# A change to a kernel

A Trainium2 kernel in raw Bass. Each change is traced through the code before it is run; then its result is given, and at the end why.

## The inputs

From the reference program:

~~~python
D_MODEL = 1024
BATCH = 1
SEQ = 256
DEPTH = 2
CTX_LEN = 256
GRID_W = 64
HEAD_DIM = 64
ATTN_WIDTH = D_MODEL // 2
SGU_WIDTH = D_MODEL // 4
FOURIER_WIDTH = D_MODEL // 4
MIX_WIDTH = ATTN_WIDTH + SGU_WIDTH + FOURIER_WIDTH
N_Q_HEADS = ATTN_WIDTH // HEAD_DIM
N_KV_HEADS = N_Q_HEADS // 4
KV_WIDTH = N_KV_HEADS * HEAD_DIM
SGU_HEAD_DIM = 64
N_SGU_HEADS = SGU_WIDTH // SGU_HEAD_DIM
FOURIER_GROUP_DIM = 64
N_FOURIER_GROUPS = FOURIER_WIDTH // FOURIER_GROUP_DIM
IN_WIDTH = ATTN_WIDTH + 2 * KV_WIDTH + 2 * SGU_WIDTH + FOURIER_WIDTH
Q_END = ATTN_WIDTH
K_END = Q_END + KV_WIDTH
V_END = K_END + KV_WIDTH
U_END = V_END + SGU_WIDTH
G_END = U_END + SGU_WIDTH
WINDOW = 128
BLOCK = 128
CHUNK = 128
D_FF = 4 * D_MODEL
ROPE_THETA = 10000.0
EPS = 1e-6
NEG_INF = -1e30
DEPTH_2 = 1
PLE_DIM = 256
LRU_WIDTH = D_MODEL
LRU_BLOCKS = 8
LRU_BLOCK = LRU_WIDTH // LRU_BLOCKS
CONV_WIDTH = 4
LRU_C = 8.0
LRU_A_MIN = 0.9
LRU_A_MAX = 0.999
GLA_HEADS = 4
GLA_RANK = 16
GLA_TAU = 16.0
def setup_inputs(seed=0):
    out = dict(first_inputs(seed))
    for name, value in second_inputs(seed + 1).items():
        if name != "x":
            out[name + "_2"] = value
    return out
def setup_inputs(seed=0):
    import zlib
    import numpy as np
    out = dict(_drawn_inputs(seed))
    spreads = {}
    factors = {'sink': 8.0,
     'b_sgu': 7.235,
     'g_sgu': 36.945,
     'ln2_g_2': 8.696,
     'ln2_b_2': 8.138,
     'w_ple_gate_2': 23.648,
     'b_ple_gate_2': 200.0,
     'p_2': 5.972,
     'w_ple_2': 5.931}
    for name, (base, spread) in spreads.items():
        noise = np.random.default_rng([zlib.crc32(name.encode()), seed]).standard_normal(out[name].shape)
        drawn = base * np.exp(spread * noise) if base else spread * noise
        out[name] = __import__('jax').numpy.asarray(drawn.astype(out[name].dtype))
    for name, factor in factors.items():
        out[name] = (out[name] * factor).astype(out[name].dtype)
    return out
~~~

## The kernel

This version passes the check below. Parts that the changes do not touch are left out, as marked.

~~~python
import math
from contextlib import ExitStack
import numpy as np
import concourse.bass as bass
from concourse import mybir
from concourse.alu_op_type import AluOpType as ALU
F32 = mybir.dt.float32
ACT = mybir.ActivationFunctionType
AX = mybir.AxisListType
NEXP = 32
CW = 4096
X, C = 0, 1
# ... lines 13 to 26 left out
        at, table = 0, {}
# ... lines 28 to 36 left out
        self.n, self.m, self.at, self.pool, self.turn, self.shut = [0] * 8, [0] * 8, {}, list(pool), 0, set()
# ... lines 38 to 44 left out
        self.at[key] = (b, self.n[b], self.m[b])
# ... lines 46 to 50 left out
        self.at[key] = (b, self.n[b], self.m[b])
# ... lines 52 to 54 left out
        self.at[key] = (b, self.n[b], self.m[b])
# ... lines 56 to 69 left out
        self.order, self.slot, self.nth, self.count, self.end, self.now, self.before = [], {}, {}, [0] * 8, {}, {}, {}
# ... lines 71 to 76 left out
class Steps:
    def __init__(self, sem):
        self.sem, self.n = sem, 0
    def up(self, ins):
        self.n += 1
        ins.then_inc(self.sem, 1)
def build(nc, A, out):
    (T1, W1), (T2, W2) = smalls()
    ctx = ExitStack()
    with ctx:
        def sb(name, w, p=128):
            return ctx.enter_context(nc.sbuf_tensor(name, [p, w], F32))
        def sem(name):
            return ctx.enter_context(nc.semaphore("s_" + name))
        SM1 = sb("SM1", max(W1, W2))
        XS_ = sb("XS", 4096)
        HN_ = sb("HN", 4096)
        CAT_ = sb("CAT", 4096)
        BIG = sb("BIG", 16384)
        RG = sb("RG", 3 * CW)
        STAT = sb("STAT", 512 * 3)
        MISC = sb("MISC", 1100)
        HOLD = sb("HOLD", 1024)
        MODT = sb("MODT", 96 * 2 + 16 * 6)
        BD = sb("BDN", 1024, 32)
        FLAG = ctx.enter_context(nc.sbuf_tensor("FLAG", [1, 40], mybir.dt.int32))
        PS = ctx.enter_context(nc.psum_tensor("PS", [128, 4096], F32))
        banks = [PS[:, 512 * i:512 * i + 512] for i in range(8)]
        def view(t, off, *dims):
            w = int(np.prod(dims))
            a = t[:, off:off + w]
            if len(dims) == 2:
                a = a.rearrange("p (a b) -> p a b", a=dims[0])
            elif len(dims) == 3:
                a = a.rearrange("p (a b c) -> p a b c", a=dims[0], b=dims[1])
            return a
        def s1(n, *dims):
            o, w = T1[n]
            return view(SM1, o, *(dims or (w,)))
        def s2(n, *dims):
            o, w = T2[n]
            return view(SM1, o, *(dims or (w,)))
        def ring(s):
            if s < 3:
                return RG[:, s * CW:(s + 1) * CW]
            if s < 7:
                return BIG[:, (s - 3) * CW:(s - 2) * CW]
# ... lines 124 to 126 left out
        s_full = [sem(f"full{i}") for i in range(8)]
        s_free = [sem(f"free{i}") for i in range(8)]
        s_landed = [sem(f"landed{i}") for i in range(8)]
        s_used = sem("used")
        s_cc, s_sm, s_in, s_sm2, s_sm3, s_out = (sem(n) for n in ("cc", "sm", "in", "sm2", "sm3", "out"))
        s_const, s_mod, s_coef, s_kz = (sem(n) for n in ("const", "mod", "coef", "kz"))
        s_sil, s_sq, s_psq, s_root = (sem(n) for n in ("sil", "sq", "psq", "root"))
        s_nrm, s_hn, s_x = (sem(n) for n in ("nrm", "hn", "x"))
        s_rq, s_rk, s_vss, s_vrt, s_vh, s_sg = (sem(n) for n in ("rq", "rk", "vss", "vrt", "vh", "sg"))
        s_mx, s_es, s_ex, s_pn = (sem(n) for n in ("mx", "es", "ex", "pn"))
        s_mt, s_ffh, s_sum = sem("mt"), sem("ffh"), sem("sum")
        s_ws, s_ws3, s_as, s_as3, s_pair, s_p1, s_hid, s_pq = (
            sem(n) for n in ("ws", "ws3", "as", "as3", "pair", "p1", "hid", "pq"))
        s_dve, s_act, s_pool = sem("dve"), sem("act"), sem("pool")
        XS = XS_[:, :].rearrange("p (k t) -> p k t", k=8)
        HN = HN_[:, :].rearrange("p (k t) -> p k t", k=8)
        CAT = CAT_[:, :].rearrange("p (k t) -> p k t", k=8)
        ones = MISC[:, 0:128]
# ... lines 145 to 147 left out
        SV = MISC[:, 662:1100]
        SILP = HOLD[:, 0:256].rearrange("p (k s) -> p k s", s=32)
        SILK = SM1[:, W1:W1 + 256]
        ROW = view(SM1, W1 + 256, 2, 512)
        FFH = view(BIG, 0, 32, 512)
        Q = [view(BIG, 1024 * s, 4, 256) for s in range(2)]
        KZ = view(BIG, 2048, 2, 512)
        V = view(BIG, 3072, 4, 128)
        U = [view(BIG, 3584 + 512 * s, 2, 256) for s in range(2)]
        GV = [view(BIG, 4608 + 512 * s, 2, 256) for s in range(2)]
        FT = [view(BIG, 5632 + 512 * s, 2, 256) for s in range(2)]
        GF = view(BIG, 6656, 2, 2, 256)
        P = view(BIG, 7680, 2, 2, 512)
        PT = view(BIG, 9728, 2, 2, 512)
        YM = [view(BIG, 14336 - 2560 * s, 8, 256) for s in range(2)]
        TMPB = [YM[s][:, 0:2, :].rearrange("p a b -> p (a b)") for s in range(2)]
        TMPA = view(BIG, 13824, 256)
        KR = view(BIG, 14080, 256)
# ... lines 166 to 198 left out
        WS1 = [view(CAT_, 3072 + 512 * i, 4, 128) for i in range(2)]
        WS2 = [view(SM1, o + 512 * i, 4, 128) for i in range(2)]
        WS4 = [view(STAT, 256 + 768 * i, 4, 128) for i in range(2)]
        AS1, AS2, AS4 = (view(CAT_, 1024 * i, 4, 256) for i in range(3))
        AS3 = HN[:, 0:4, 256:512]
        P1_, QS, QS7 = (HOLD[:, 256 * i:256 * i + 256] for i in range(3))
        def blocks(u):
            if u < UP:
                key, k, at, n = ("w_ff1", 0, 1 + u // 2), 4, 256 * (u % 2), 512
                k0 = 0
            else:
                key, k, at, n = ("w_ff2", 0, (u - UP) // 2), 8, 0, 256
                k0 = 4 * (u % 2)
            w = ring(R.slot[key]).rearrange("p (k n) -> p k n", n=n)
            return key, [w[:, k * half + k0:k * half + k0 + 4, at + 128 * row:at + 128 * row + 128]
# ... lines 214 to 217 left out
        def pair_sums(p):
            return [(view(HN_, 1024 * (p % 3), 4, 256) if p >= 16 else view(CAT_, 1024 * (1, 0, 2)[p % 3], 4, 256))[:, i, :]
# ... lines 220 to 232 left out
        def stat(s, slot):
            return STAT[:, 768 * s + 256 * slot:768 * s + 256 * slot + 256]
        XAP = view(BIG, 0, 8, 260)
        XA = view(BIG, 2080, 8, 256)
        R_ = view(BIG, 4128, 8, 256)
        S_ = view(BIG, 6176, 8, 256)
        I_ = view(BIG, 8224, 8, 256)
        Q2 = view(BIG, 10272, 4, 256)
        K2 = view(BIG, 11296, 4, 256)
        V2 = view(BIG, 12320, 2, 1024)
        LG = view(BIG, 14368, 4, 256)
        GLR = view(BIG, 15392, 256)
# ... lines 245 to 248 left out
        SIDE = XS[:, :, 256:512]
        YA, GA = S_, SIDE
        G4, A4 = view(HN_, 0, 4, 256), view(HN_, 1024, 4, 256)
# ... lines 252 to 256 left out
        PW = own(HN, 1)
        ID2 = MODT[:, 0:128]
        AL = 2.0 ** 0.25
        s_xz, s_xa, s_lab, s_lco, s_lth, s_la, s_lmu, s_lrt, s_ya = (
            sem(n) for n in ("xz", "xa", "lab", "lco", "lth", "la", "lmu", "lrt", "ya"))
        s_gl, s_lg, s_pga, s_pma, s_pmb = (sem(n) for n in ("gl", "lg", "pga", "pma", "pmb"))
        s_dec, s_et, s_qk, s_st, s_yb, s_ym = (sem(n) for n in ("dec", "et", "qk", "st", "yb", "ym"))
        s_zc, s_zn, s_h1 = (sem(n) for n in ("zc", "zn", "h1"))
        s_rmx, s_rex, s_gts, s_msk, s_flag = (sem(n) for n in ("rmx", "rex", "gts", "msk", "flag"))
        GATES = (("ga", 2), ("ma", 10), ("go", 8), ("mb", 12))
        BIASES = 24
        LGT = SV[:, 0:64].rearrange("p (a e) -> p a e", a=2)
        POS = SV[:, 0:64].rearrange("p (a e) -> p a e", a=2)
        MSK = SV[:, 128:192].rearrange("p (a e) -> p a e", a=2)
        TM = SV[:, 192:256].rearrange("p (a e) -> p a e", a=2)
        GTE = SV[:, 256:320].rearrange("p (a e) -> p a e", a=2)
        EQ = SV[:, 320:384].rearrange("p (a e) -> p a e", a=2)
        M8 = SV[:, 384:400].rearrange("p (a e) -> p a e", a=2)
        c4b = SV[:, 400:408].rearrange("p (a e) -> p a e", a=2)
        GTT = STAT[0:32, 1024:1280]
        IOTA, IOTA2, TRI, ONE1 = HOLD[:, 256:384], HOLD[:, 384:512], HOLD[:, 768:896], onet[:, 0:128]
# ... lines 278 to 284 left out
        AV = CAT_[:, 0:1024]
        AVT = CAT_[:, 1024:2048]
        YV = CAT_[:, 2048:3072]
        XT = CAT_[:, 2560:3072]
        SEL = CAT_[:, 3072:3328].rearrange("p (a s) -> p a s", a=2)
        SELG = CAT_[:, 3328:3584].rearrange("p (a s) -> p a s", a=2)
        SCT = STAT[:, 1280:1536]
        G1_, S1_ = (view(STAT, 512 * i, 2, 256) for i in range(2))
# ... lines 293 to 298 stand in the diff
            sem(n) for n in ("sel", "selg", "gh", "sgm", "av", "scat", "more", "mcopy"))
        s_dfull = [sem(f"dfull{i}") for i in range(8)]
        s_dfree = [sem(f"dfree{i}") for i in range(8)]
        s_dsg, s_dact = (sem(n) for n in ("dsg", "dact"))
# ... lines 303 to 310 stand in the diff
        @block.tensor
        def _(pe):
            def take(key, quiet=False):
                b = F.take(key, quiet)
                if F.n[b] > 1:
                    pe.wait_ge(s_free[b], F.n[b] - 1)
                return b
            def read_out(key):
# ... lines 319 to 349 left out
            def mean(key, ks, src, w):
                b = take(("ms",) + key)
# ... lines 352 to 355 left out
            def mean_summed(key, ks, src, w):
                b = take(("ms",) + key)
# ... lines 358 to 363 left out
            def mean_post(kind, l, s):
                key = ("p" + kind[0], l, s)
                total, last = (6, 0) if (kind, l) == ("ff", 0) else (0, 7)
                b = take(("ms",) + key)
                pe.wait_ge(s_sum, SUM[key] + 1)
                pe.matmul(banks[b][:, 0:256], ones, own(HN, s)[:, total, :], start=True, stop=False)
                pe.wait_ge(s_psq, psq(kind, l, s, 7))
                pe.matmul(banks[b][:, 0:256], ones, own(HN, s)[:, last, :], start=False, stop=True).then_inc(s_full[b], 1)
            def w_in(l, s, i):
                N = own(HN, s)
# ... lines 374 to 472 left out
            def merge(part, l, s):
                mean_summed((part, l, s), PARTS[part], own(HN, s), o512 if part == "mA" else o256)
# ... lines 475 to 483 left out
            def ff1(l, s, c, n):
                w = chunk(("w_ff1", l, c), ("h", l, X, 4 * c + 3)).rearrange("p (k n) -> p k n", k=8)
                b = take(("h", l, s, 4 * c + n))
                for k in range(8):
                    if c + n == 0:
                        pe.wait_ge(s_hn, NORM["ff", l, s] + k + 1)
                    m = pe.matmul(banks[b][:, 0:256], w[:, k, 128 * n:128 * n + 128], own(HN, s)[:, k, :], start=k == 0, stop=k == 7)
# ... lines 491 to 517 left out
            def down_unit(u):
# ... lines 519 to 527 left out
                for i in range(4):
                    p = 4 * (u - UP) + i
                    first, last = p % 16 == 0, p % 16 == 15
                    k1, k2, made = pair_tiles(p)
# ... lines 532 to 875 left out
            def upright(b):
                for i in range(4):
                    m = pe.transpose(banks[b][:, 128 * i:128 * i + 128], XT[:, 128 * i:128 * i + 128], ID2)
# ... lines 879 to 887 left out
            def activated(ex, half, wd):
                b = take(("at", ex, half))
                pe.wait_ge(s_av, 4 * ex + 2 * half + 2)
                for i in range(wd // 128):
                    c, hh = (2 * half + i // 2, i % 2) if wd == 512 else (2 * half + i, 0)
                    m = pe.transpose(banks[b][:, i * 128:i * 128 + 128], AV[:, c * 256 + hh * 128:c * 256 + hh * 128 + 128], ID2)
# ... lines 894 to 899 left out
            def expert(ex, broad):
# ... lines 901 to 921 left out
                for c in range(4):
                    if c % 2 == 0:
                        for q in c, c + 1:
                            b = take(("up", ex, q), quiet=True)
                            rows = slice(32 * q, 32 * q + 32)
                            onehot = ID2[rows, 32 * q + ex:32 * q + ex + 1].broadcast_to([32, cap])
# ... lines 928 to 943 left out
                for tt in range(2):
                    m = pe.transpose(banks[b][:, tt * 128:tt * 128 + 128], SELG[:, tt, :], ID2)
# ... lines 946 to 977 left out
            def dense(ex):
                b = dense_take(("gb", ex))
                selw = ID2[0:32, ex:ex + 1].broadcast_to([32, 128])
                pe.matmul(banks[b][:, 0:256], selw, GTT, start=True, stop=True).then_inc(s_dfull[b], 1)
                for c in range(4):
                    w = expert_chunk(ex, c)
                    for j in range(2):
                        b = dense_take(("g", ex, 2 * c + j))
                        for k in range(8):
                            m = pe.matmul(banks[b][:, 0:256], w[:, k, j * 256:j * 256 + 128], HN[:, k, 0:256], start=k == 0, stop=k == 7)
                        m.then_inc(s_dfull[b], 1)
                        b = dense_take(("u", ex, 2 * c + j), quiet=j == 1)
                        for k in range(8):
                            m = pe.matmul(banks[b][:, 0:256], w[:, k, j * 256 + 128:j * 256 + 256], HN[:, k, 0:256], start=k == 0, stop=k == 7)
# ... lines 992 to 1017 left out
            with nc.body("pe_sparse", valid_engines=[mybir.EngineType.PE]):
# ... lines 1019 to 1029 left out
                pe.sem_inc(s_join, 1)
# ... lines 1031 to 1033 left out
            def end_take(key):
                b = FZ.take(key)
                if FZ.n[b] > 1:
                    pe.wait_ge(s_zfree[b], FZ.n[b] - 1)
                return b
            FZ.turn = 4
            b = end_take(("mu",))
            for k in range(8):
# ... lines 1042 to 1063 stand in the diff
                with nc.body(f"pe_broad{ex}", parent=at, valid_engines=[mybir.EngineType.PE]):
                    expert(ex, True)
                    pe.br(f"pe_next{ex}").branch_hint(hints[ex, "out"])
            with nc.body("pe_dense", parent=fork, valid_engines=[mybir.EngineType.PE]):
                for b in range(4, 8):
                    pe.wait_ge(s_free[b], taken[b])
                for d in range(8):
                    pe.matmul(accap(d), BD[0:32, d * 128:d * 128 + 128], GTT, start=d % 2 == 0, stop=False, skip_group_check=True)
# ... lines 1072 to 1074 left out
                pe.sem_inc(s_join, 1)
                pe.br("pe_end")
        @block.scalar
        def _(act):
# ... lines 1079 to 1086 left out
            def evac(dst, key, fn=ACT.Copy, part=slice(0, 256), rows=slice(0, 128), bias=None, scale=None):
                b = full(key)
                if bias is not None:
                    i = act.activation(dst, banks[b][rows, part], fn, bias=bias)
                elif scale is not None:
                    i = act.activation(dst, banks[b][rows, part], fn, scale=scale)
# ... lines 1093 to 1100 left out
            def squares(l, s, kind):
                for k in range(8):
# ... lines 1103 to 1106 left out
                    act.activation(own(HN, s)[:, k, :], own(XS, s)[:, k, :], ACT.Square).then_inc(s_sq, 1)
            def merge_squares(part, l, s):
                for i, k in enumerate(PARTS[part]):
# ... lines 1110 to 1115 left out
                    act.activation(own(HN, s)[:, k, :], own(CAT, s)[:, k, :], ACT.Square).then_inc(s_sq, 1)
            def root(key, s=0, slot=0):
                freed(("ms",) + key)
                S.up(act.activation(stat(s, slot), HOLD[:, 256 * s:256 * s + 256], ACT.Ln))
                act.wait_ge(s_act, S.n)
                act.activation(stat(s, slot), stat(s, slot), ACT.Exp, scale=-0.5).then_inc(s_root, 1)
            def log_exp():
                act.preload_act_table_set("natural_log_exp_and_others")
            def shifted(kind, l, s):
# ... lines 1125 to 1127 left out
                for k in range(8):
                    act.wait_ge(s_nrm, NORM[kind, l, s] + k + 1)
                    n = own(HN, s)[:, k, :]
                    act.activation(n, n, ACT.Identity, bias=mod(l)[:, 8 * part + k, s:s + 1]).then_inc(s_hn, 1)
            def projected(l, s, i):
# ... lines 1133 to 1138 left out
                elif i == 4:
                    b = full(key)
                    act.activation(KZ[0:64, 0, ks], banks[b][0:64, 0:256], ACT.Copy)
                    act.activation(KZ[64:128, 1, ks], banks[b][64:128, 0:256], ACT.Copy).then_inc(s_free[b], 1)
# ... lines 1143 to 1150 left out
            def value_roots(l, s):
                act.wait_ge(s_vss, MIX[l, s] + 1)
                S.up(act.activation(SV[:, 32:40], SV[:, 16:24], ACT.Ln))
                act.wait_ge(s_act, S.n)
                act.activation(SV[:, 48:56], SV[:, 32:40], ACT.Exp, scale=-0.5).then_inc(s_vrt, 1)
# ... lines 1156 to 1161 left out
            def exponentials(l, s, i):
                wd = 512 if s == X else 256
                if i < 8:
# ... lines 1165 to 1169 left out
                    for hf in range(2):
                        b = full(("s", l, s, i, hf))
                        act.activation(P[:, par, hf, 0:wd], banks[b][:, 0:wd], ACT.Exp, bias=mx[:, hf:hf + 1], scale=0.125,
# ... lines 1173 to 1183 left out
            def joined(l, s, n):
                evac(YM[s][:, n, :], ("y", l, s, n))
                freed(("y", l, s, n))
                act.activation(own(HN, s)[:, n, :], YM[s][:, n, :], ACT.Square).then_inc(s_psq, 1)
# ... lines 1188 to 1192 left out
            def mlp_out(l, s, d):
                evac(own(CAT, s)[:, d, :], ("o2", l, s, d))
                freed(("o2", l, s, d))
                if l:
                    act.activation(own(HN, s)[:, d, :], own(CAT, s)[:, d, :], ACT.Square).then_inc(s_psq, 1)
# ... lines 1198 to 1207 left out
            def down_squares(s, d):
# ... lines 1209 to 1211 left out
                act.activation(own(HN, s)[:, at, :], own(CAT, s)[:, d, :], ACT.Square).then_inc(s_psq, 1)
            def down_sums(q):
# ... lines 1214 to 1216 left out
                act.activation(P1_, banks[b][:, 0:256], ACT.Copy).then_inc(s_p1, 1)
# ... lines 1218 to 1227 left out
            act.activation(SILK, HOLD[:, 0:256], ACT.Copy).then_inc(s_sil, 1)
# ... lines 1229 to 1371 left out
            act.dma_start(ID2, A["ident"]).then_inc(s_sm2, 16)
            def lru_gates(k):
                evac(R_[:, k, :], ("lr", k), ACT.Sigmoid, bias=s2("lru_b_r")[:, k:k + 1])
                evac(I_[:, k, :], ("li", k), ACT.Sigmoid, bias=s2("lru_b_i")[:, k:k + 1])
            for k in range(8):
                evac(XAP[:, k, 3:259], ("xa", k))
            c0, c1, c2, c3, c4 = (SV[:, 64 + 8 * i:72 + 8 * i] for i in range(5))
            act.wait_ge(s_sm2, 48)
            S.up(act.activation(c0, s2("lam"), ACT.Abs))
            act.wait_ge(s_act, S.n)
            act.activation(c0, c0, ACT.Exp, scale=-1.0).then_inc(s_lab, 1)
            evac(GLR[0:16, :], ("glr",), rows=slice(0, 16))
            def decays(h):
# ... lines 1385 to 1388 left out
                act.activation(ET, ET, ACT.Exp, scale=-1.0).then_inc(s_et, 1)
            for n in range(4):
                evac(Q2[:, n, :], ("q2", n), scale=128.0 ** -0.5)
                if n == 1:
# ... lines 1393 to 1396 left out
                    S.up(act.activation(A4, A4, ACT.Exp, scale=-1.0))
                    act.wait_ge(s_act, S.n)
                    act.activation(A4, A4, ACT.Ln, bias=1.0).then_inc(s_gl, 1)
# ... lines 1400 to 1406 left out
            for k in range(8):
                b, n, m = F.at[("lr", k)]
                act.wait_ge(s_free[b], n)
                act.activation(S_[:, k, :], R_[:, k, :], ACT.Tanh, scale=c4[:, k:k + 1]).then_inc(s_lth, 1)
            for k in range(8):
                act.activation(R_[:, k, :], R_[:, k, :], ACT.Exp, scale=c3[:, k:k + 1]).then_inc(s_la, 1)
# ... lines 1413 to 1418 left out
            for g, (name, c0_) in enumerate(GATES):
                for k in range(8):
                    if name == "ga":
                        evac(SIDE[:, k, :], (name, k), ACT.Gelu_apprx_tanh)
                    elif name == "ma":
                        act.wait_ge(s_ya, k + 1)
                        evac(XAP[:, k, 0:256], (name, k), ACT.Sigmoid)
                    elif name == "go":
                        act.wait_ge(s_pga, k + 1)
                        evac(SIDE[:, k, :], (name, k), ACT.Silu)
                    else:
                        act.wait_ge(s_pma, k + 1)
                        evac(XAP[:, k, 0:256], (name, k), ACT.Sigmoid)
# ... lines 1432 to 1443 left out
            for k in range(4):
                evac(PW[:, k, :], ("pw", k))
            for k in range(8):
                act.wait_ge(s_zc, k + 1)
                act.activation(SIDE[:, k, :], XS[:, k, 0:256], ACT.Square).then_inc(s_sq, 1)
            log_exp()
            root(("ln1",))
            for k in range(4, 8):
                evac(PW[:, k, :], ("pw", k))
            for k in range(8):
                act.wait_ge(s_zn, k + 1)
                act.activation(HN[:, k, 0:256], XS[:, k, 0:256], ACT.Identity, bias=s2("ln1_b")[:, k:k + 1]).then_inc(s_h1, 1)
            act.wait_ge(s_rmx, 1)
            for tt in range(2):
                act.activation(TM[:, tt, :], LGT[:, tt, :], ACT.Exp, bias=c4b[:, tt, 2:3]).then_inc(s_rex, 1)
# ... lines 1459 to 1465 left out
            def gathered(ex):
                evac(XT, ("xt", ex), part=slice(0, 512))
                b = full(("xg", ex))
                act.activation(XG[ex % 2][:, :, 0:64].rearrange("p (h i) s -> p h i s", h=2),
                               banks[b][:, :].rearrange("p (i h s) -> p h i s", i=4, h=2), ACT.Copy).then_inc(s_free[b], 1)
            def expert(ex, broad):
# ... lines 1472 to 1479 left out
                for c in range(4):
                    gh, sg = (v[:, c % 2, 0:128 * sides].rearrange("p (h n) -> p h n", h=sides) for v in (G1_, S1_))
                    act.wait_ge(s_gh, 4 * ex + c + 1)
                    act.activation(sg, gh, ACT.Sigmoid, scale=1.702).then_inc(s_sgm, 1)
                if ex + 1 < NEXP:
                    gathered(ex + 1)
                for c in range(2):
                    b, n, m = F.at["dn", ex, c]
                    act.wait_ge(s_used, 6 * ex + 5 + c)
                    act.activation(YV[:, c * wd:c * wd + wd], banks[b][:, 0:wd], ACT.Copy).then_inc(s_free[b], 1)
            def dense(ex):
# ... lines 1491 to 1494 left out
                act.activation(GBC[:, ex % 2, :], banks[b][:, 0:256], ACT.Copy).then_inc(s_dfree[b], 1)
                for f in range(8):
                    b, n, m = FG.at["g", ex, f]
                    act.wait_ge(s_dfree[b], n)
                    act.activation(SG[:, f % 2, :], GH[:, f % 2, :], ACT.Sigmoid, scale=1.702).then_inc(s_dsg, 1)
# ... lines 1500 to 1506 left out
            with nc.body("act_sparse", valid_engines=[mybir.EngineType.Activation]):
# ... lines 1508 to 1512 left out
                        jump.branch_hint(hints[ex])
                    with nc.body(f"act_narrow{ex}", valid_engines=[mybir.EngineType.Activation]):
                        expert(ex, False)
                        act.br(f"act_next{ex}")
                    nc.switch_bb(f"act_next{ex}")
                act.wait_ge(s_scat, NEXP)
                act.sem_inc(s_join, 1)
# ... lines 1520 to 1527 stand in the diff
            act.activation(stat(0, 0), HOLD[:, 0:256], ACT.Sqrt).then_inc(s_zrt, 1)
# ... lines 1529 to 1538 stand in the diff
                    act.br(f"act_next{ex}").branch_hint(hints[ex, "out"])
            with nc.body("act_dense", parent=fork, valid_engines=[mybir.EngineType.Activation]):
                for ex in range(NEXP):
                    dense(ex)
                act.wait_ge(s_dsg, 8 * NEXP)
                act.sem_inc(s_join, 1)
                act.br("act_end")
        @block.vector
        def _(dve):
# ... lines 1548 to 1555 left out
            def step(ins):
                D.up(ins)
                dve.wait_ge(D.sem, D.n)
            def turned(l, c):
# ... lines 1560 to 1562 left out
                bias = s1(f"b_ada{l}")[:, 4 * c:4 * c + 4].rearrange("p (j o) -> p j o", o=1).broadcast_to([128, 4, 2])
# ... lines 1564 to 1567 left out
                dve.tensor_tensor(mod(l)[:, 4 * c:4 * c + 4, :], sums, bias, ALU.add).then_inc(s_mod, 1)
# ... lines 1569 to 1572 left out
            def mean_read(key, eps, s=0):
                b = full(("ms",) + key)
                dve.tensor_scalar(HOLD[:, 256 * s:256 * s + 256], banks[b][:, 0:256], eps, None, ALU.add).then_inc(s_free[b], 1)
            def refined(key, s=0, slot=0):
                r, me, tm = stat(s, slot), HOLD[:, 256 * s:256 * s + 256], HOLD[:, 512 + 256 * s:768 + 256 * s]
                dve.wait_ge(s_root, ROOT[key] + 1)
                step(dve.tensor_tensor(tm, r, r, ALU.mult))
                step(dve.scalar_tensor_tensor(tm, tm, -0.5, me, ALU.mult, ALU.mult))
                step(dve.scalar_tensor_tensor(r, tm, 1.5, r, ALU.add, ALU.mult))
# ... lines 1582 to 1585 left out
            def prenorm(kind, l, s):
# ... lines 1587 to 1589 left out
                for k in range(8):
                    dve.scalar_tensor_tensor(own(HN, s)[:, k, :], own(XS, s)[:, k, :], coef(l, i)[:, k, s:s + 1], r,
                                             ALU.mult, ALU.mult).then_inc(s_nrm, 1)
            def post(kind, l, s):
# ... lines 1594 to 1598 left out
                for k in range(9):
                    if k < 8:
                        D.up(dve.scalar_tensor_tensor(Y[:, k, :], Y[:, k, :], coef(l, i)[:, k, s:s + 1], r, ALU.mult, ALU.mult))
                    if k:
                        dve.wait_ge(s_dve, first + k)
                        x = own(XS, s)[:, k - 1, :]
# ... lines 1605 to 1619 left out
            def value_norm(l, s):
# ... lines 1621 to 1625 left out
                step(dve.tensor_reduce(SV[:, 0:8], sq, AX.X, ALU.add))
                dve.tensor_scalar(SV[:, 16:24], SV[:, 0:8], 1.0 / 64, 1e-6, ALU.mult, ALU.add).then_inc(s_vss, 1)
                dve.wait_ge(s_vrt, MIX[l, s] + 1)
                r, tm = SV[:, 48:56], SV[:, 56:64]
                step(dve.tensor_tensor(tm, r, r, ALU.mult))
                step(dve.scalar_tensor_tensor(tm, tm, -0.5, SV[:, 16:24], ALU.mult, ALU.mult))
                step(dve.scalar_tensor_tensor(r, tm, 1.5, r, ALU.add, ALU.mult))
                rb = SV[:, 48:56].rearrange("p (a o) -> p a o", o=1).broadcast_to([128, 8, 64])
# ... lines 1634 to 1636 left out
            def gated(l, s):
                for j in range(2):
                    b = full(("sg", l, s, j))
                    cj = own(CAT, s)[:, 4 + j, :]
                    bias = s1(f"b_sgu{l}", 2, 128)[:, j:j + 1, :].broadcast_to([128, 2, 128])
                    dve.tensor_tensor(cj.rearrange("p (a t) -> p a t", t=128), banks[b][:, 0:256].rearrange("p (a t) -> p a t", t=128),
                                      bias, ALU.add).then_inc(s_free[b], 1)
# ... lines 1644 to 1682 left out
            def weight_sums(u):
# ... lines 1684 to 1692 left out
                dve.tensor_tensor(WS2[i], WS1[i], wa1, ALU.subtract).then_inc(s_ws, 1)
                dve.wait_ge(s_ws, 3 * u + 2)
                dve.tensor_tensor(WS4[i], wa2, WS2[i], ALU.subtract).then_inc(s_ws, 1)
            def half_sums():
                x1, x2, c1, c2 = (own(HN, s)[:, 4 * half:4 * half + 4, :] for s in (X, C) for half in range(2))
                dve.wait_ge(s_hn, NORM["ff", 0, X] + 8)
                dve.tensor_tensor(AS1, c1, x1, ALU.subtract).then_inc(s_as, 1)
                dve.wait_ge(s_as, 1)
                dve.tensor_tensor(AS2, c2, AS1, ALU.subtract).then_inc(s_as, 1)
                dve.wait_ge(s_as, 2)
                dve.tensor_tensor(AS4, x2, AS2, ALU.subtract).then_inc(s_as, 1)
                full(("h", 0, C, 3))
                dve.tensor_tensor(AS3, c2, c1, ALU.subtract).then_inc(s_as, 1)
            def pair_sum(p):
                k1, k2, made = pair_tiles(p)
# ... lines 1708 to 1719 left out
                dve.tensor_tensor(a4, x[:, k2, :], a2, ALU.subtract).then_inc(s_as, 1)
# ... lines 1721 to 1764 left out
            dve.memset(HOLD[:, 0:256], 0.0).then_inc(s_const, 1)
            dve.memset(ones, 1.0 / 1024).then_inc(s_const, 1)
# ... lines 1767 to 1916 left out
            for h in range(4):
                b = full(("lz", h))
                dve.tensor_scalar(G4[:, h, :], banks[b][:, 0:256], s2("gla_b")[:, h:h + 1], None, ALU.add).then_inc(s_free[b], 1)
# ... lines 1920 to 1999 left out
            for g, (name, c0_) in enumerate(GATES):
                for k in range(8):
                    freed((name, k))
                    if name == "ga":
                        dve.tensor_tensor(YA[:, k, :], YA[:, k, :], SIDE[:, k, :], ALU.mult).then_inc(s_pga, 1)
# ... lines 2005 to 2007 left out
                    elif name == "mb":
                        dve.tensor_tensor(SIDE[:, k, :], SIDE[:, k, :], XAP[:, k, 0:256], ALU.mult).then_inc(s_pmb, 1)
# ... lines 2010 to 2017 left out
                    if k == 7:
                        r = rstd(("gla", g), 1e-5)
                        for vt in range(2):
                            dve.scalar_tensor_tensor(YB[:, 2 * g + vt, :], OC[:, vt, :], s2("gla_g")[:, vt:vt + 1], r,
# ... lines 2022 to 2024 left out
            for k in range(8):
                b = full(("z", k))
                dve.scalar_tensor_tensor(XS[:, k, 0:256], XS[:, k, 0:256], AL, banks[b][:, 0:256], ALU.mult, ALU.add).then_inc(s_free[b], 1)
            b = full(("mu",))
            dve.tensor_copy(HOLD[:, 0:256], banks[b][:, 0:256]).then_inc(s_free[b], 1)
            freed(("mu",))
            for k in range(8):
                dve.tensor_tensor(XS[:, k, 0:256], XS[:, k, 0:256], HOLD[:, 0:256], ALU.subtract).then_inc(s_zc, 1)
            r = rstd(("ln1",), 1e-5)
            for k in range(8):
                dve.scalar_tensor_tensor(XS[:, k, 0:256], XS[:, k, 0:256], s2("ln1_g")[:, k:k + 1], r, ALU.mult, ALU.mult).then_inc(s_zn, 1)
            brt = s2("b_router").rearrange("p (o e) -> p o e", o=1).broadcast_to([128, 2, 32])
# ... lines 2037 to 2119 left out
            def dense(ex):
                bup = s2("b_up", 32, 16)
# ... lines 2122 to 2146 left out
            step(dve.tensor_copy(SV[:, 0:64], banks[b][:, 0:64]))
            dve.wait_ge(s_sm3, 48)
            select(0)
            step(dve.tensor_reduce(SV[0:1, 410:411], banks[b][0:1, 64:96], AX.X, ALU.max))
            dve.tensor_scalar(FLAG[0:1, 32:33], SV[0:1, 410:411], 128.0, None, ALU.is_gt).then_inc(s_flag, 1)
# ... lines 2152 to 2159 left out
            with nc.body("dve_sparse", valid_engines=[mybir.EngineType.DVE]):
# ... lines 2161 to 2169 left out
                    nc.switch_bb(f"dve_next{ex}")
                dve.wait_ge(s_scat, NEXP)
                dve.sem_inc(s_join, 1)
                dve.br("dve_end")
            nc.switch_bb("dve_end")
            dve.wait_ge(s_join, 3)
            D = Steps(s_dvez)
            for k in range(8):
# ... lines 2178 to 2187 stand in the diff
            dve.tensor_scalar(HOLD[:, 0:256], banks[b][:, 0:256], 1e-5, None, ALU.add).then_inc(s_zfree[b], 1)
            dve.wait_ge(s_zrt, 1)
# ... lines 2190 to 2204 stand in the diff
                with nc.body(f"dve_broad{ex}", parent=at, valid_engines=[mybir.EngineType.DVE]):
                    expert(ex, True)
                    dve.br(f"dve_next{ex}").branch_hint(hints[ex, "out"])
            D = Steps(s_dveg)
            with nc.body("dve_dense", parent=fork, valid_engines=[mybir.EngineType.DVE]):
                for ex in range(NEXP):
                    dense(ex)
                dve.wait_ge(s_dact, 8 * NEXP)
                dve.sem_inc(s_join, 1)
                dve.br("dve_end")
        @block.gpsimd
        def _(pool):
            S = Steps(s_pool)
            def add(H, i, k, last, key):
# ... lines 2219 to 2221 left out
                if last:
                    pool.wait_ge(s_pool, S.n)
                    pool.sem_inc(s_sum, 1)
            def sums(key, ks):
                H, ks, n = own(HN, key[2]), ks if len(ks) == 2 else ks[:-1], 0
# ... lines 2227 to 2231 left out
            def post(kind, l, s, n):
                pool.wait_ge(s_psq, psq(kind, l, s, n))
                add(own(HN, s), 0, n, n == 6, None)
# ... lines 2235 to 2249 left out
            def weight_sum(u):
                key, (wa1, wa2, wb1, wb2) = blocks(u)
                pool.wait_ge(s_ws, 3 * u + 1)
                pool.tensor_tensor(wb1, wa1, wb1, ALU.subtract).then_inc(s_ws3, 1)
            def pair_sum(p):
                k1, k2, made = pair_tiles(p)
# ... lines 2256 to 2264 left out
                pool.tensor_tensor(pair_sums(p)[2], c[:, k2, :], c[:, k1, :], ALU.subtract).then_inc(s_as3, 1)
            def down_post(d):
                for s in X, C:
                    pool.wait_ge(s_psq, psq("ff", 0, s, d))
                    add(own(HN, s), 6, 7, d == 6, None)
                    pool.wait_ge(s_pool, S.n)
                    pool.sem_inc(s_pq, 1)
# ... lines 2272 to 2296 left out
        def _(sp):
            def landing(key, src):
                sp.dma_start(ring(R.slot[key]), src).then_inc(s_landed[R.slot[key]], 16)
            def full(key):
                b, n, m = F.at[key]
                sp.wait_ge(s_full[b], m)
# ... lines 2303 to 2311 left out
            sp.dma_start(SM1[:, 0:first], A["sm1"][:, 0:first]).then_inc(s_cc, 16)
            early = [k for k in R.order if k in R.end]
            for i, key in enumerate(early):
# ... lines 2315 to 2317 left out
                if key == ("w_in", 0, C, 1):
                    sp.dma_start(SM1[:, first:W1], A["sm1"][:, first:W1]).then_inc(s_sm, 16)
            sp.wait_ge(s_ym, 8)
            sp.dma_start(HOLD[:, 256:512], A["iota"]).then_inc(s_sm3, 16)
            sp.dma_start(HOLD[:, 768:896], A["tri"]).then_inc(s_sm3, 16)
            for i in range(6 * NEXP + 2):
                key = ("expert", i // 6, i % 6) if i < 6 * NEXP else ("w_ple_gate", i - 6 * NEXP)
                if 4 <= i < 7:
                    full(R.end[R.now[R.turn[i]]])
                if i == 7:
                    full(("z", 7))
                    sp.dma_start(BUPR, A["b_up_rows"]).then_inc(s_sm3, 16)
                    full(("pw", 7))
# ... lines 2331 to 2340 stand in the diff
    pos = np.arange(256)
    row, col = (pos // 64).astype(np.float32), (pos % 64).astype(np.float32)
    inv = (np.float32(10000.0) ** (-np.arange(16, dtype=np.float32) / np.float32(16))).astype(np.float32)
    ar, ac = row[:, None] * inv[None], col[:, None] * inv[None]
    ang = np.concatenate([ar, ar, ac, ac], 1).astype(np.float64)
    c["ropec"] = np.tile(np.cos(ang).T, (2, 1))
    c["ropes"] = np.tile(np.sin(ang).T, (2, 1))
    rot = np.zeros((128, 128))
# ... lines 2349 to 2372 left out
def pack(table, width, vals):
    sm = np.zeros((128, width), np.float32)
    for n, (o, w) in table.items():
        v = np.asarray(vals[n])
        v = v.reshape(v.shape[0], -1)
        assert v.shape[1] == w, (n, v.shape, w)
# ... lines 2379 to 2385 left out
def layout(inp):
# ... lines 2387 to 2422 left out
    for n, s in (("conv_b", "conv_b_2"), ("lru_b_r", "lru_b_r_2"), ("lru_b_i", "lru_b_i_2"), ("lam", "lru_lambda_2"),
                 ("gla_b", "gla_b_gate_2"), ("gla_g", "gla_norm_g_2"), ("ln1_g", "ln1_g_2"), ("ln1_b", "ln1_b_2"),
                 ("ln2_g", "ln2_g_2"), ("ln2_b", "ln2_b_2"), ("b_ple", "b_ple_gate_2")):
# ... lines 2426 to 2459 left out
~~~

## The check

Each version is built for the chip and then run in the instruction-level simulator with its race detector on. The run must end, and the outputs must be finite and agree with the reference within bounds. A version can fail by a data race, a semaphore race, a deadlock, NaN or inf, wrong values, a read of memory that it has not written, or a refusal by the build. The simulator fills memory that was never written with NaN and refuses most reads of bytes that still belong to an earlier tile.

## Change 1, to the kernel above

~~~diff
--- before.py
+++ after.py
@@ -293,6 +293,7 @@
         U1_ = view(HOLD, 0, 2, 512)[:, :, 0:256]
         BUPR = CAT_[:, 3584:4096]
         ZO = CAT_[:, 0:2048].rearrange("p (k t) -> p k t", k=8)
+        ZG, EV = (view(BIG, 8192 + 2056 * i, 8, 257) for i in range(2))
         def accap(d):
             return banks[d // 2][:, (d % 2) * 256:(d % 2) * 256 + 256]
         s_sel, s_selg, s_gh, s_sgm, s_av, s_scat, s_more, s_mcopy = (
@@ -303,8 +304,8 @@
         s_join = sem("join")
         s_zfull = [sem(f"zfull{i}") for i in range(8)]
         s_zfree = [sem(f"zfree{i}") for i in range(8)]
-        s_zz, s_zzc, s_zsq, s_zrt, s_zn2, s_h2, s_fin = (
-            sem(n) for n in ("zz", "zzc", "zsq", "zrt", "zn2", "h2", "fin"))
+        s_zz, s_zzc, s_zg, s_zsq, s_zsum, s_zrt, s_zr, s_zn2, s_h2, s_gate, s_fin = (
+            sem(n) for n in ("zz", "zzc", "zg", "zsq", "zsum", "zrt", "zr", "zn2", "h2", "gate", "fin"))
         s_dvef, s_dveg, s_dvez, s_actf, s_actg, s_actz = (sem(n) for n in ("dvef", "dveg", "dvez", "actf", "actg", "actz"))
         FG, FZ = Fills(range(4, 8)), Fills(range(8))
         block = ctx.enter_context(nc.Block())
@@ -1042,22 +1043,23 @@
                 pe.wait_ge(s_zz, k + 1)
                 m = pe.matmul(banks[b][:, 0:256], ones, XS[:, k, 0:256], start=k == 0, stop=k == 7)
             m.then_inc(s_zfull[b], 1)
-            b = end_take(("ms",))
-            for k in range(8):
-                pe.wait_ge(s_zsq, k + 1)
-                m = pe.matmul(banks[b][:, 0:256], ones, SIDE[:, k, :], start=k == 0, stop=k == 7)
-            m.then_inc(s_zfull[b], 1)
             for c in range(2):
                 s, nth = R.get(("w_ple_gate", c), R.turn[(6 * NEXP + c) % 8])
+                assert s in (3, 4)
                 pe.wait_ge(s_landed[s], 16 * nth)
                 w = ring(s).rearrange("p (k n) -> p k n", k=8)
                 for n in range(4):
                     b = end_take(("e", 4 * c + n))
                     for k in range(8):
                         if c + n == 0:
-                            pe.wait_ge(s_h2, k + 1)
-                        m = pe.matmul(banks[b][:, 0:256], w[:, k, 128 * n:128 * n + 128], HN[:, k, 0:256], start=k == 0, stop=k == 7)
-                    m.then_inc(s_zfull[b], 1)
+                            pe.wait_ge(s_zg, k + 2)
+                        pe.matmul(banks[b][:, 0:257], w[:, k, 128 * n:128 * n + 128], ZG[:, k, :], start=k == 0, stop=False)
+                    pe.matmul(banks[b][:, 256:257], ID2, s2("b_ple")[:, 4 * c + n:4 * c + n + 1],
+                              start=False, stop=True).then_inc(s_zfull[b], 1)
+                    if c == 0 and n == 1:
+                        b = end_take(("ms",))
+                        pe.wait_ge(s_zsum, 7)
+                        pe.matmul(banks[b][:, 0:256], ones, SIDE[:, 0, :], start=True, stop=True).then_inc(s_zfull[b], 1)
             for ex in range(NEXP):
                 was, at = ahead[ex]
                 F.back(was)
@@ -1520,8 +1522,13 @@
                 act.br("act_end")
             nc.switch_bb("act_end")
             act.wait_ge(s_join, 3)
+            act.wait_ge(s_zz, 8)
+            act.activation(ZG[:, :, 256:257], s2("ln2_b", 8, 1), ACT.Copy).then_inc(s_zg, 1)
+            act.wait_ge(s_zg, 1)
             for k in range(8):
                 act.wait_ge(s_zzc, k + 1)
+                act.activation(ZG[:, k, 0:256], XS[:, k, 0:256], ACT.Copy, scale=s2("ln2_g")[:, k:k + 1]).then_inc(s_zg, 1)
+            for k in range(8):
                 act.activation(SIDE[:, k, :], XS[:, k, 0:256], ACT.Square).then_inc(s_zsq, 1)
             b, n, m = FZ.at["ms",]
             act.wait_ge(s_zfree[b], n)
@@ -1529,10 +1536,9 @@
             for k in range(8):
                 act.wait_ge(s_zn2, k + 1)
                 act.activation(HN[:, k, 0:256], XS[:, k, 0:256], ACT.Identity, bias=s2("ln2_b")[:, k:k + 1]).then_inc(s_h2, 1)
-            for k in range(8):
                 b, n, m = FZ.at["e", k]
-                act.wait_ge(s_zfull[b], m)
-                act.activation(ZO[:, k, :], banks[b][:, 0:256], ACT.Sigmoid, bias=s2("b_ple")[:, k:k + 1]).then_inc(s_zfree[b], 1)
+                act.wait_ge(s_zfree[b], n)
+                act.activation(ZO[:, k, :], EV[:, k, 0:256], ACT.Sigmoid, bias=EV[:, k, 256:257]).then_inc(s_gate, 1)
             for ex in range(NEXP):
                 with nc.body(f"act_broad{ex}", parent=ahead[ex], valid_engines=[mybir.EngineType.Activation]):
                     expert(ex, True)
@@ -2178,10 +2184,14 @@
                 dve.scalar_tensor_tensor(XS[:, k, 0:256], HN[:, k, 0:256], AL, accap(k), ALU.mult, ALU.add).then_inc(s_zz, 1)
             b, n, m = FZ.at["mu",]
             dve.wait_ge(s_zfull[b], m)
-            dve.tensor_copy(HOLD[:, 0:256], banks[b][:, 0:256]).then_inc(s_zfree[b], 1)
-            dve.wait_ge(s_zfree[b], n)
             for k in range(8):
-                dve.tensor_tensor(XS[:, k, 0:256], XS[:, k, 0:256], HOLD[:, 0:256], ALU.subtract).then_inc(s_zzc, 1)
+                dve.tensor_tensor(XS[:, k, 0:256], XS[:, k, 0:256], banks[b][:, 0:256], ALU.subtract).then_inc(s_zzc, 1)
+            dve.wait_ge(s_zzc, 8)
+            dve.memset(STAT[:, 256:257], 1.0).then_inc(s_zfree[b], 1)
+            for k in range(1, 8):
+                dve.wait_ge(s_zsq, k + 1)
+                dve.tensor_tensor(SIDE[:, 0, :], SIDE[:, 0, :], SIDE[:, k, :], ALU.add).then_inc(s_zsum, 1)
+                dve.wait_ge(s_zsum, k)
             b, n, m = FZ.at["ms",]
             r, tm = stat(0, 0), HOLD[:, 512:768]
             dve.wait_ge(s_zfull[b], m)
@@ -2190,15 +2200,21 @@
             step(dve.reciprocal(r, r))
             step(dve.tensor_tensor(tm, r, r, ALU.mult))
             step(dve.scalar_tensor_tensor(tm, tm, -0.5, HOLD[:, 0:256], ALU.mult, ALU.mult))
-            step(dve.scalar_tensor_tensor(r, tm, 1.5, r, ALU.add, ALU.mult))
-            for k in range(8):
-                dve.scalar_tensor_tensor(XS[:, k, 0:256], XS[:, k, 0:256], s2("ln2_g")[:, k:k + 1], r, ALU.mult, ALU.mult).then_inc(s_zn2, 1)
-            for k in range(8):
+            dve.scalar_tensor_tensor(r, tm, 1.5, r, ALU.add, ALU.mult).then_inc(s_zr, 1)
+            dve.wait_ge(s_zr, 1)
+            dve.wait_ge(s_zg, 9)
+            def gate(k):
                 b, n, m = FZ.at["e", k]
-                dve.wait_ge(s_zfree[b], n)
-                dve.wait_ge(s_h2, k + 1)
-                step(dve.tensor_tensor(ZO[:, k, :], ZO[:, k, :], PW[:, k, :], ALU.mult))
-                dve.tensor_tensor(ZO[:, k, :], ZO[:, k, :], HN[:, k, 0:256], ALU.add).then_inc(s_fin, 1)
+                dve.tensor_tensor(XS[:, k, 0:256], ZG[:, k, 0:256], r, ALU.mult).then_inc(s_zn2, 1)
+                dve.wait_ge(s_zfull[b], m)
+                dve.tensor_tensor(EV[:, k, :], banks[b][:, 0:257], STAT[:, 0:257], ALU.mult).then_inc(s_zfree[b], 1)
+            for k in range(9):
+                if k < 8:
+                    gate(k)
+                if k:
+                    dve.wait_ge(s_gate, k)
+                    step(dve.tensor_tensor(ZO[:, k - 1, :], ZO[:, k - 1, :], PW[:, k - 1, :], ALU.mult))
+                    dve.tensor_tensor(ZO[:, k - 1, :], ZO[:, k - 1, :], HN[:, k - 1, 0:256], ALU.add).then_inc(s_fin, 1)
             D = Steps(s_dvef)
             for ex in range(NEXP):
                 D.n, at = ahead[ex]
@@ -2331,10 +2347,10 @@
                 if i >= 8:
                     sp.wait_ge(s_used, i - 7)
                 landing(key, source(key))
-            for c in range(2):
-                sp.wait_ge(s_fin, 4 * c + 4)
-                sp.dma_start(out[:, 4 * c:4 * c + 4, :], ZO[:, 4 * c:4 * c + 4, :]).then_inc(s_out, 16)
-            sp.wait_ge(s_out, 32)
+            for k0, k1 in (0, 4), (4, 7), (7, 8):
+                sp.wait_ge(s_fin, k1)
+                sp.dma_start(out[:, k0:k1, :], ZO[:, k0:k1, :]).then_inc(s_out, 16)
+            sp.wait_ge(s_out, 48)
 def constants():
     c = {}
     c["ident"] = np.eye(128)
~~~

### Trace

1. Hunks in order.
- H1: new views `ZG` = BIG[8192:10248] and `EV` = BIG[10248:12304], each 8×257.
- H2: new semaphores `s_zg`, `s_zsum`, `s_zr`, `s_gate`.
- H3 (PE): gate matmuls read `ZG` with width 257, plus an `ID2`×`b_ple` matmul into column 256. The "ms" fill moves after e1 as one matmul on `SIDE[:,0]`, waiting on `s_zsum` 7. Adds `assert s in (3, 4)`.
- H4 (ACT): writes `ZG` column 256 from `ln2_b` and `ZG[:,k,0:256]` from `XS`×`ln2_g`. The squares move to their own loop.
- H5 (ACT): the loops merge; Sigmoid reads `EV`, waits on `s_zfree`, increments `s_gate`.
- H6 (DVE): subtracts the mean straight from PSUM, memsets `STAT[:,256]`, sums `SIDE` in place.
- H7 (DVE): `gate(k)` writes `XS` and `EV`; the final multiply/add lags by one trip.
- H8 (SP): three output DMAs, wait for 48.

2. Space and aliasing. `ring(s)` for s=3..6 is BIG[(s-3)·4096 ...]. Slots 3 and 4 cover BIG[0:8192], slot 5 covers 8192:12288, slot 6 starts at 12288. `ZG` lies in slot 5 and `EV` reaches 16 floats into slot 6. 6·32 = 192 and 192 % 8 = 0, so the gate weights use `R.turn[0]` and `R.turn[1]`. The lines that set `R.turn` are left out, so the assert cannot be evaluated. If it holds, the weights do not overlap `ZG`. The last expert chunks in slots 5 and 6 were read by PE before its `s_join` increment, and ACT writes `ZG` after `wait_ge(s_join, 3)`. No new allocation is made.

3. Banks. `FZ.turn = 4`. The body of `Fills.take` is left out. With a rotation, mu=4, e0=5, e1=6, ms=7, e2=0, e3=1, e4=2, e5=3, e6=4, e7=5. Can e2 overwrite bank 0 while DVE still reads `accap(0/1)`? The mu matmuls waited for `s_zz` up to 8, which fires on completion of those reads, and PE issues e2 later. Closed. e6 waits for `s_zfree[4]` ≥ 1, now raised by the memset, which follows `dve.wait_ge(s_zzc, 8)`. All eight PSUM reads of the mean are therefore complete. e7 waits for `s_zfree[5]` ≥ 1 from the `EV` write in `gate(0)`.

4. `s_zg` counting. The column copy makes it 1, and ACT waits for that before going on. Tile k makes it k+2, so k=0 gives 2, k=3 gives 5 and k=7 gives 9. PE waits for k+2 and DVE waits for 9, which matches. A single in-order engine increments it. `act.wait_ge(s_zz, 8)` precedes the first write.

5. Squares. The loop `act.activation(SIDE[:, k, :], XS[:, k, 0:256], ACT.Square)` lost its own wait. The preceding loop already waited for `s_zzc` up to 8 on the same queue, so all of `XS` is centred by then. Does `gate(k)` overwrite `XS[:,k,0:256]` before the square has read it? DVE passed `s_zsq` ≥ 8 at sum trip k=7, and `s_zg` ≥ 9 covers the `ZG` reads of `XS`. Both readers are finished.

6. Sum loop. k=1 waits for `s_zsq` 2 (squares 0 and 1), adds, and waits for `s_zsum` 1. k=4 waits for 5, then 4. k=7 waits for 8, then 7. Each in-place add is separated from the next by a semaphore. PE waits for `s_zsum` 7 and then reads `SIDE[:,0]` against `ones` = 1/1024, which gives the same mean of squares as before.

7. `HOLD[:,0:256]` is now first written in this phase by the eps add. Earlier users (`U1_`) finished before the join. ACT's Sqrt waits for `s_zfree[7]`. `r` = `stat(0,0)` = STAT[:,0:256]. The column 256 set by the memset lies in `G1_`, whose readers ended before `s_join` reached 3. Is the memset ordered before `gate(0)` reads `STAT[:, 0:257]`? Nothing in DVE waits on `s_zfree[4]` directly. The Trainium skill ("PSUM — Partial Sum Buffer") states that VectorE's queue is strict FIFO, but "VectorE: DVE Perf Modes" warns that a same-engine read-after-write still needs a semaphore or an intervening op. `dve.wait_ge(s_zsum, k)` and `dve.wait_ge(s_zr, 1)` wait for completion of later DVE instructions, which supplies both. The refined `r` is guarded by `s_zr`.

8. PSUM accumulation. Width 257 ≤ 512 fits one bank. `start=k == 0` clears the bank's bits, and the eight matmuls set columns 0..256. The `ID2` matmul has `start=False` on column 256, whose bit is set, so it adds `b_ple`. `ID2` is 128×128 and the moving operand is [128,1] fp32 in SBUF. All operands are element-aligned. `gate` reads one PSUM input and one SBUF input, which is legal.

9. Arithmetic. The old input to the gate was h = xc·g·r + b, so Wᵀh + b_ple = r·Wᵀ(g·xc) + (Wᵀb + b_ple). The factor r is per token (column) and identical on all partitions, because it comes from a `ones` matmul. So multiplying columns 0:256 by r after the matmul is exact algebra. Column 256 is multiplied by 1.0 and serves as the per-partition bias `EV[:,k,256:257]`. `XS` = `ZG`·r and then `HN` = `XS` + `ln2_b` reproduce h. Only rounding order changes.

10. ACT merged loop. Trip k waits for `s_zn2` k+1, writes `HN[:,k]`, waits for `s_zfree[b]` ≥ n, then runs Sigmoid. For e0 this is `s_zfree[5]` ≥ 1; for e3, `s_zfree[1]` ≥ 1; for e6, `s_zfree[4]` ≥ 2 (memset, then `gate(6)`); for e7, `s_zfree[5]` ≥ 2. Could e0's wait be met by a different increment? The second increment of bank 5 comes from `gate(7)`, which DVE reaches only after `s_gate` ≥ 6. The value 1 is therefore unique to `gate(0)`. Earlier DVE reads of `HN` completed at `s_zz` 8.

11. Removed `dve.wait_ge(s_h2, k + 1)`. DVE's final add reads `HN[:,k-1]` after `wait_ge(s_gate, k)`. That increment sits on the Sigmoid issued directly after the Identity that writes `HN[:,k-1]`, on ACT's FIFO queue. A further DVE `step` lies between the wait and the read. Completion of the later ACT instruction stands in for the earlier one, and the same wait covers `ZO`. `PW` = `HN[:,:,256:512]` is untouched.

12. Deadlock. PE e0 and e1 need `s_zg`, which needs `s_zzc`, which needs mu. ms needs `s_zsum`, which needs `s_zsq`. DVE needs ms, then `s_zrt`, then the gates. e2..e5 take banks 0–3 for the first time, without a wait. e6 needs the memset, which comes early. e7 needs `gate(0)`, which needs only e0 and `r`. ACT trip k needs `gate(k)`, and DVE trip k needs `s_gate` k after `gate(k)`. The chain has no cycle.

13. Output. `s_fin` 4, 7 and 8 cover tiles 0:4, 4:7 and 7:8. Three DMAs × 16 = 48, and only the full count is awaited.

14. Weighing. No printed line yields a certain fault. The residual risks are the unseen slot order behind the assert, the one-column matmul, and reliance on ACT's order. The riskiest new access is DVE's read of `HN[:, k - 1, 0:256]`, closed by `dve.wait_ge(s_gate, k)` on the following ACT instruction. The forecast is that the version passes.

Verdict before the run: it passes the check (chance of passing: 80 in 100).

### Result

The version passed the check. It also gave the right result on a Trainium2 chip.

## Why change 1 passed

A near version failed with a data race:

~~~text
PsumBankConflict: PSUM bank conflict (core 0): Activation READ(PS) and the earlier DVE READ(PS) both use PSUM bank 5, partitions 0-31, and nothing orders them: the earlier instruction is DVE instruction #2031 and engine Activation is only synchronized with DVE instructions through #2030.
Prior Instruction I-28752 : DVE TensorTensor wait:S[s_zfull5]>=1 out=[dt.float32@CAT_set:[[4096, 128], [1, 256]]] in=[dt.float32@PS_set+2560:[[4096, 128], [1, 256]], dt.float32@STAT_set:[[1536, 128], [1, 256]]] op=AluOpType.mult  update:S[s_ev]++1
[cut]
~~~

From that version to this one (the hunks that bear on the fault; 2 others are left out):

~~~diff
--- before.py
+++ after.py
@@ -1055,9 +1054,10 @@
                         if c + n == 0:
                             pe.wait_ge(s_zg, k + 2)
-                        m = pe.matmul(banks[b][:, 0:257], w[:, k, 128 * n:128 * n + 128], ZG[:, k, :], start=k == 0, stop=k == 7)
-                    m.then_inc(s_zfull[b], 1)
+                        pe.matmul(banks[b][:, 0:257], w[:, k, 128 * n:128 * n + 128], ZG[:, k, :], start=k == 0, stop=False)
+                    pe.matmul(banks[b][:, 256:257], ID2, s2("b_ple")[:, 4 * c + n:4 * c + n + 1],
+                              start=False, stop=True).then_inc(s_zfull[b], 1)
                     if c == 0 and n == 1:
                         b = end_take(("ms",))
-                        pe.wait_ge(s_zsum, 1)
+                        pe.wait_ge(s_zsum, 7)
                         pe.matmul(banks[b][:, 0:256], ones, SIDE[:, 0, :], start=True, stop=True).then_inc(s_zfull[b], 1)
             for ex in range(NEXP):
@@ -1535,12 +1535,9 @@
             act.activation(stat(0, 0), HOLD[:, 0:256], ACT.Sqrt).then_inc(s_zrt, 1)
             for k in range(8):
-                b, n, m = FZ.at["e", k]
                 act.wait_ge(s_zn2, k + 1)
                 act.activation(HN[:, k, 0:256], XS[:, k, 0:256], ACT.Identity, bias=s2("ln2_b")[:, k:k + 1]).then_inc(s_h2, 1)
-                act.wait_ge(s_zfull[b], m)
-                act.activation(EB[:, k:k + 1], banks[b][:, 256:257], ACT.Identity, bias=s2("b_ple")[:, k:k + 1]).then_inc(s_eb, 1)
-                act.wait_ge(s_eb, k + 1)
-                act.wait_ge(s_ev, k + 1)
-                act.activation(ZO[:, k, :], ZO[:, k, :], ACT.Sigmoid, bias=EB[:, k:k + 1]).then_inc(s_es2, 1)
+                b, n, m = FZ.at["e", k]
+                act.wait_ge(s_zfree[b], n)
+                act.activation(ZO[:, k, :], EV[:, k, 0:256], ACT.Sigmoid, bias=EV[:, k, 256:257]).then_inc(s_gate, 1)
             for ex in range(NEXP):
                 with nc.body(f"act_broad{ex}", parent=ahead[ex], valid_engines=[mybir.EngineType.Activation]):
@@ -2189,11 +2186,11 @@
             dve.wait_ge(s_zfull[b], m)
             for k in range(8):
-                i = dve.tensor_tensor(XS[:, k, 0:256], XS[:, k, 0:256], banks[b][:, 0:256], ALU.subtract).then_inc(s_zzc, 1)
+                dve.tensor_tensor(XS[:, k, 0:256], XS[:, k, 0:256], banks[b][:, 0:256], ALU.subtract).then_inc(s_zzc, 1)
             dve.wait_ge(s_zzc, 8)
-            dve.sem_inc(s_zfree[b], 1)
+            dve.memset(STAT[:, 256:257], 1.0).then_inc(s_zfree[b], 1)
             for k in range(1, 8):
                 dve.wait_ge(s_zsq, k + 1)
-                step(dve.tensor_tensor(SIDE[:, 0, :], SIDE[:, 0, :], SIDE[:, k, :], ALU.add))
-            dve.sem_inc(s_zsum, 1)
+                dve.tensor_tensor(SIDE[:, 0, :], SIDE[:, 0, :], SIDE[:, k, :], ALU.add).then_inc(s_zsum, 1)
+                dve.wait_ge(s_zsum, k)
             b, n, m = FZ.at["ms",]
             r, tm = stat(0, 0), HOLD[:, 512:768]
@@ -2211,12 +2208,10 @@
                 dve.tensor_tensor(XS[:, k, 0:256], ZG[:, k, 0:256], r, ALU.mult).then_inc(s_zn2, 1)
                 dve.wait_ge(s_zfull[b], m)
-                dve.tensor_tensor(ZO[:, k, :], banks[b][:, 0:256], r, ALU.mult).then_inc(s_ev, 1)
+                dve.tensor_tensor(EV[:, k, :], banks[b][:, 0:257], STAT[:, 0:257], ALU.mult).then_inc(s_zfree[b], 1)
             for k in range(9):
                 if k < 8:
                     gate(k)
                 if k:
-                    b, n, m = FZ.at["e", k - 1]
-                    dve.wait_ge(s_es2, k)
-                    dve.sem_inc(s_zfree[b], 1)
+                    dve.wait_ge(s_gate, k)
                     step(dve.tensor_tensor(ZO[:, k - 1, :], ZO[:, k - 1, :], PW[:, k - 1, :], ALU.mult))
                     dve.tensor_tensor(ZO[:, k - 1, :], ZO[:, k - 1, :], HN[:, k - 1, 0:256], ALU.add).then_inc(s_fin, 1)
~~~

The fragile place is column 256 of each gate bank, which holds the bias beside the 256 token columns. The rule, from the Trainium skill ("PSUM — Partial Sum Buffer"): two engines on one bank × quadrant at once collide, even read against read at disjoint columns.

In the near version ACT read `banks[b][:, 256:257]` into `EB` after `act.wait_ge(s_zfull[b], m)`, and DVE read `banks[b][:, 0:256]` after the same semaphore. ACT's `wait_ge(s_zn2, k + 1)` reached only the DVE instruction before that read: #2030 against #2031. The message names DVE's read by `s_zfull5`, `s_ev` and `PS_set+2560` (5 × 512), the first gate bank. The ACT instruction is cut from the message; the `EB` activation is the only ACT read of PSUM in that loop, and it follows the `s_zn2` wait.

This version leaves one reader per gate bank. `dve.tensor_tensor(EV[:, k, :], banks[b][:, 0:257], STAT[:, 0:257], ALU.mult)` takes all 257 columns after `s_zfull[b]`. PE adds `b_ple` through `ID2`, and the memset of `STAT[:, 256:257]` to 1.0 passes the bias unscaled. ACT reads only `EV` in SBUF, after `act.wait_ge(s_zfree[b], n)`. Before the change ACT's Sigmoid was the sole reader of these banks. No chip run of the near version is shown; the page gives `PSUM_COLLISION` when the reads overlap.

The trace in hindsight. Steps 8 and 10 decided it: DVE reads all 257 columns, and ACT waits on `s_zfree[b]` before reading `EV`. The trace never named the two-engine bank collision as the risk and picked the `HN` read as riskiest. Step 10 holds: `gate(7)` follows `dve.wait_ge(s_gate, k)` at k = 6, so ACT has passed e0's wait before `s_zfree[5]` reaches 2. Steps 2 and 3 rested on left-out lines (`R.turn`, `Fills.take`). The pass settles the assert and the one-column matmul; the message confirms e0 in bank 5.

To carry over. When one matmul output packs a bias column beside data in a PSUM bank, list every engine that reads that bank. Two engines' reads of one bank × quadrant released by the same full semaphore, with no further wait between them, are unordered, and they conflict even at disjoint columns.
